# A change to a kernel

A Trainium2 kernel in raw Bass. Each change is traced through the code before it is run; then its result is given, and at the end why.

## The inputs

From the reference program:

~~~python
D_MODEL = 1024
BATCH = 1
SEQ = 256
DEPTH = 1
HEAD_DIM = 64
Q_BLOCK = 128
N_BRANCH = 4
BRANCH_WIDTH = 256
MOBA_HEADS = 4
MOBA_BLOCK = 256
MOBA_TOPK = 3
DIFF_HEADS = 4
DIFF_QK_DIM = 32
DIFF_V_DIM = 2 * DIFF_QK_DIM
SB_HEADS = 4
SWA_Q_HEADS = 4
SWA_KV_HEADS = 2
SWA_WINDOW = 128
REL_BUCKETS = 32
REL_MAX_DIST = 128
N_BIAS_HEADS = MOBA_HEADS + DIFF_HEADS + SWA_Q_HEADS
N_GROUPS = 4
EXPERTS_PER_GROUP = 8
N_EXPERTS = N_GROUPS * EXPERTS_PER_GROUP
EXPERT_TOPK = 2
D_EXPERT = 512
MOE_BLOCK = 128
NORM_EPS = 1e-6
MOBA_COLS = 3 * MOBA_HEADS * HEAD_DIM
DIFF_COLS = DIFF_HEADS * (4 * DIFF_QK_DIM + DIFF_V_DIM)
SB_COLS = 3 * SB_HEADS * HEAD_DIM
SWA_COLS = (SWA_Q_HEADS + 2 * SWA_KV_HEADS) * HEAD_DIM
IN_COLS = MOBA_COLS + DIFF_COLS + SB_COLS + SWA_COLS
kernel_name = "hybrid_gated_moba_diff_stickbreak_swa_hmoe"
_drawn_inputs = setup_inputs
def setup_inputs(seed: int = 0) -> dict:
    key = jax.random.key(seed)
    ks = jax.random.split(key, 24)
    def nrm(k, shape, scale):
        return jax.random.normal(k, shape, jnp.float32) * scale
    return {
        "x": nrm(ks[0], (BATCH, SEQ, D_MODEL), 1.0),
        "rel_bias": nrm(ks[1], (REL_BUCKETS, N_BIAS_HEADS), 0.5),
        "g_mix": 1.0 + nrm(ks[2], (DEPTH, D_MODEL), 0.02),
        "w_in": nrm(ks[3], (DEPTH, D_MODEL, IN_COLS), D_MODEL ** -0.5),
        "diff_lq1": nrm(ks[4], (DEPTH, DIFF_QK_DIM), 0.1),
        "diff_lk1": nrm(ks[5], (DEPTH, DIFF_QK_DIM), 0.1),
        "diff_lq2": nrm(ks[6], (DEPTH, DIFF_QK_DIM), 0.1),
        "diff_lk2": nrm(ks[7], (DEPTH, DIFF_QK_DIM), 0.1),
        "diff_subln": 1.0 + nrm(ks[8], (DEPTH, DIFF_V_DIM), 0.02),
        "swa_sinks": nrm(ks[9], (DEPTH, SWA_Q_HEADS), 1.0),
        "w_gate": nrm(ks[10], (DEPTH, N_BRANCH, D_MODEL, D_MODEL), D_MODEL ** -0.5),
        "w_br": nrm(ks[11], (DEPTH, N_BRANCH, BRANCH_WIDTH, D_MODEL), BRANCH_WIDTH ** -0.5),
        "w_o": nrm(ks[12], (DEPTH, D_MODEL, D_MODEL), D_MODEL ** -0.5),
        "g_ffn": 1.0 + nrm(ks[13], (DEPTH, D_MODEL), 0.02),
        "w_route_group": nrm(ks[14], (DEPTH, D_MODEL, N_GROUPS), D_MODEL ** -0.5),
        "b_route_group": nrm(ks[15], (DEPTH, N_GROUPS), 0.01),
        "w_route_expert": nrm(ks[16], (DEPTH, D_MODEL, N_EXPERTS), D_MODEL ** -0.5),
        "b_route_expert": nrm(ks[17], (DEPTH, N_EXPERTS), 0.01),
        "w1": nrm(ks[18], (DEPTH, N_EXPERTS, D_MODEL, D_EXPERT), D_MODEL ** -0.5),
        "w3": nrm(ks[19], (DEPTH, N_EXPERTS, D_MODEL, D_EXPERT), D_MODEL ** -0.5),
        "w2": nrm(ks[20], (DEPTH, N_EXPERTS, D_EXPERT, D_MODEL), D_EXPERT ** -0.5),
        "g_final": 1.0 + nrm(ks[21], (D_MODEL,), 0.02),
    }
def setup_inputs(seed=0):
    import zlib
    import numpy as np
    out = dict(_drawn_inputs(seed))
    spreads = {}
    factors = {'diff_subln': 9.782,
     'swa_sinks': 45.652,
     'b_route_group': 64.0,
     'b_route_expert': 4.767,
     'g_final': 7.523,
     'g_ffn': 3.242}
    for name, (base, spread) in spreads.items():
        noise = np.random.default_rng([zlib.crc32(name.encode()), seed]).standard_normal(out[name].shape)
        drawn = base * np.exp(spread * noise) if base else spread * noise
        out[name] = jnp.asarray(drawn.astype(out[name].dtype))
    for name, factor in factors.items():
        out[name] = (out[name] * factor).astype(out[name].dtype)
    return out
~~~

## The kernel

This version passes the check below. Parts that the changes do not touch are left out, as marked.

~~~python
from contextlib import ExitStack
import concourse.bass as bass
from concourse import mybir
F32 = mybir.dt.float32
F32R = mybir.dt.float32r
BF16 = mybir.dt.bfloat16
I32 = mybir.dt.int32
ALU = mybir.AluOpType
ACT = mybir.ActivationFunctionType
AX = mybir.AxisListType.X
P = 128
TOK = 256
NT = TOK // P
D = 1024
KD = D // P
HD = 64
EPS = 1e-6
BANK = 512
NEG = 1.0e30
C_ID, C_SLOT, C_IOTA = 0, 128, 192
C_GE, C_ONE, C_DIAG, C_W = 232, 360, 488, 872
CAP = 64
NG, EPG = 4, 8
NE = NG * EPG
DE = 512
CE = DE // P
PAIRS = NE // 2
BLOCKS = TOK // CAP
UNIT = 4096
RING, RING1 = 10, 5
EXPERT_SLOTS = (0, 8, 9, 1, 2, 3, 5, 4, 6, 7)
PAIR_UNITS = 6
# ... lines 33 to 40 stand in the diff
QK = dict(Aq=0, Ak=2, Bq1=4, Bq2=5, Bk1=6, Bk2=7, Cq=8, Ck=10, Dq=12, Dk=14)
V_AT = [0, 256, 512, 768]
LAM_INIT = 0.2
LAST_ORDER = (0, 2, 1, 3)
def projection_blocks():
    s64, s32 = HD ** -0.5, 32 ** -0.5
# ... lines 47 to 57 left out
def hybrid_decoder_layer(nc, a, out):
# ... lines 59 to 68 left out
    with ExitStack() as ctx:
        at = [16512]
        def place(name, shape, dt=F32, offset=None):
            size = 2 if dt == BF16 else 4
            for n in shape[1:]:
                size *= n
            if offset is None:
                offset = at[0]
                at[0] += (size + 31) // 32 * 32
            return nc.alloc_sbuf_tensor_at(name, list(shape), dt, offset=offset)
        sem = lambda name: ctx.enter_context(nc.semaphore(name))
        bank = [ctx.enter_context(nc.psum_tensor(f"bank{i}", [P, BANK], F32)) for i in range(8)]
# ... lines 81 to 84 left out
        gfin = place("gfin", [P, D], offset=cst_at + 4 * C_GE)
# ... lines 86 to 97 left out
        y_hi = place("y_hi", [P, D], F32R, offset=x_at)
        y_lo = place("y_lo", [P, D], F32R, offset=x_at + 4 * D)
# ... lines 100 to 102 left out
        hk_2 = place("hk_2", [P, NT, KD, P], BF16, offset=hk_at + 2 * NT * D)
        hT_at = at[0]
        hT_hi = place("hT_hi", [P, KD, TOK], F32R)
        h2T = place("h2T", [P, KD, TOK], offset=hT_at)
        xT = place("xT", [P, KD, P], offset=hT_at)
        hid = place("hid", [P, DE], offset=hT_at + 4 * D)
        hidT = place("hidT", [P, CE, P], offset=hT_at + 4 * D + 4 * DE)
        merged = hk[:].rearrange("p t k q -> p t (k q)")
        wr = place("wr", [P, KD, NG + NE])
        gmix = place("gmix", [P, KD])
# ... lines 113 to 119 stand in the diff
        warm = scalars[:, 2:3]
        nm = place("nm", [P, 2, 2, 2])
        lsum = place("lsum", [P, 2, 2, 2])
        esink = place("esink", [P, 2, 2])
        shared = at[0]
        ring_at = 229344 - RING * UNIT * 4
        units = [place(f"unit{s}", [P, UNIT], offset=ring_at + 4 * UNIT * ((s + 3) % RING)) for s in range(RING)]
        low = [place(f"low{s}", [P, KD, BANK], F32R, offset=ring_at + 4 * UNIT * (s + 3)) for s in range(RING1)]
        slot_at = lambda s: ring_at + 4 * UNIT * (s + 3)
        br_low = [place(f"br_low{s}", [P, 2, D], F32R, offset=slot_at(s)) for s in range(RING1)]
        br_high = [place(f"br_high{s}", [P, 2, D], F32R, offset=slot_at(s) + 2 * UNIT) for s in range(RING1)]
        high = [place(f"high{i}", [P, KD, BANK], F32R, offset=ring_at + 4 * UNIT * (RING1 + i + 3)) for i in range(2)]
        xg = place("xg", [P, NT, D], offset=ring_at + 4 * UNIT * 9)
# ... lines 133 to 149 left out
        bias = place("bias", [P, 12, TOK])
# ... lines 151 to 158 left out
        pickT = place("pickT", [P, NT, P], F32R)
# ... lines 160 to 179 left out
        flag = place("flag", [P, 1], I32)
        assert at[0] <= ring_at
        rest = place("rest", [P, NT, KD, P], offset=ring_at)
        dram_vec = nc.dram_tensor("dram_vec", (12, MAP), F32, kind="Internal").ap()
        ident = cst[:, C_ID:C_ID + P]
        at_or_after = cst[:, C_GE:C_GE + P]
        ones = cst[:, C_ONE:C_ONE + P]
        slot_no = cst[:, C_SLOT:C_SLOT + CAP]
# ... lines 188 to 194 stand in the diff
        s_last = [sem(f"s_last{i}") for i in range(len(LAST_PIECES))]
        def split_count(xi, k):
            return 4 + 2 * (xi - 1) + k // 4 + 1 if xi else k // 2 + 1
        def parts(xi, piece):
            u = where[split[xi]]
            size = 4 if xi else 2
            ks = slice(size * piece, size * piece + size)
            cols = slice(BANK - TOK, BANK) if split[xi] == ("in", 5, 0) else slice(0, BANK)
            w = units[u % RING1][:].rearrange("p (k n) -> p k n", k=KD)
            return w[:, ks, cols], high[xi % 2][:, ks, cols], low[u % RING1][:, ks, cols]
# ... lines 205 to 211 left out
        def high_part(act, xi, piece):
# ... lines 213 to 216 left out
            if split[xi] == ("in", 4, 0):
                act.wait_ge(s["queries"], 16 * 4)
            part_free(act, xi)
            w, hi, lo = parts(xi, piece)
            nc.scalar.activation(hi, w, ACT.Copy).then_inc(s["high"], 1)
        def low_part(eng, ops, xi, piece):
            eng.wait_ge(s["high"], split_count(xi, (4 if xi else 2) * piece))
            w, hi, lo = parts(xi, piece)
            ops.tensor_tensor(lo, w, hi.bitcast(F32), ALU.subtract).then_inc(s["low"], 1)
# ... lines 226 to 232 left out
        main, over = moe_sems("moe"), moe_sems("over")
        s_over_unit = [sem(f"s_over_unit{i}") for i in range(PAIR_UNITS)]
# ... lines 235 to 237 left out
        def slot_of(n):
            return EXPERT_SLOTS[n % RING]
        def unit_value(n, i=0):
            k = slot_of(n)
            first = EXPERT_SLOTS.index(k)
            return i * (16 * PAIR_UNITS * STEP // RING) + 16 * (slot_uses[k] + (n - first) // RING + 1)
        def free_of(n, i=0):
            p, r = divmod(n, PAIR_UNITS)
            p = i * STEP + p
            return ((main["A"], p + 1), (main["B"], p + 1), (main["Y"], 2 * p + 2))[r // 2]
        def expert_source(r, expert):
            w = (a["w1"], a["w3"], a["w2"])[r // 2]
            e = expert + r % 2
            rows = CE if r >= 4 else KD
# ... lines 252 to 257 stand in the diff
            return b + 1 + (c if b == D_ else 0)
        def branch_bank(b, j):
            return bank[(6, 7, 2, 3)[j] if b == D_ else 6 + j % 2]
        block = ctx.enter_context(nc.Block())
        @block.sync
        def _(sp):
            sp.dma_start(x[:, 0, :], a["x"][0, 0:P, :]).then_inc(s_x[0], 16)
            sp.dma_start(cst[:, 0:C_GE], a["constants"][:, 0:C_GE]).then_inc(s["cst"], 16)
            sp.dma_start(x[:, 1, :], a["x"][0, P:TOK, :]).then_inc(s_x[1], 16)
            sp.dma_start(gmix[:], a["g_mix"][0].rearrange("(p k) -> p k", k=KD)).then_inc(s["cst"], 16)
            def small_loads():
                sp.dma_start(cst[:, C_GE:], a["constants"][:, C_GE:]).then_inc(s["tri"], 16)
# ... lines 270 to 293 left out
            for u, (kind, i, n) in enumerate(stream):
                if u >= RING1:
                    released(u - RING1)
                dst = units[u % RING1]
                if kind == "in":
                    wide = min(BANK, 2816 - BANK * i)
                    src = w_in[:, :, BANK * i:BANK * i + wide]
                    dst = dst[:].rearrange("p (k n) -> p k n", k=KD)[:, :, BANK - wide:]
                    if i == 4:
# ... lines 303 to 306 left out
                        src, dst = src[:, :, 0:TOK], dst[:, :, 0:TOK]
                elif kind == "gate":
                    src = a["w_gate"][0, i].rearrange("(p k) n -> p k n", k=KD)[:, :, BANK * n:BANK * (n + 1)]
                    dst = dst[:].rearrange("p (k n) -> p k n", k=KD)
                elif kind == "br":
                    src = a["w_br"][0, i].rearrange("(c p) n -> p c n", p=P)
                    dst = dst[:, 0:2 * D].rearrange("p (c n) -> p c n", c=2)
                else:
                    src = w_o[:, :, BANK * i:BANK * (i + 1)]
                    dst = dst[:].rearrange("p (k n) -> p k n", k=KD)
                if u == 0:
                    sp.dma_start(dst[:, 0:4, :], src[:, 0:4, :]).then_inc(s["first_half"], 16)
                    dst, src = dst[:, 4:, :], src[:, 4:, :]
                sp.dma_start(dst, src).then_inc(s_unit[u % RING1], 16)
                if u == 1:
                    small_loads()
            def load_expert_unit(n, i=0, loop=False):
# ... lines 324 to 333 left out
                else:
                    sp.wait_ge(*free_of(n - RING, i))
                p, r = divmod(n, PAIR_UNITS)
                sp.dma_start(unit_view(slot_of(n), r), expert_source(r, (i * STEP + p) * 2)).then_inc(s_unit[slot_of(n)], 16)
            head = 2 * PAIR_UNITS
            for n in range(RING):
                load_expert_unit(n)
            for half in range(2):
                for n in (RING, RING + 1):
                    if half == 0:
                        sp.wait_ge(s["half_up"], 1)
                    else:
                        sp.wait_ge(*free_of(n - RING))
                    part = (slice(None), slice(2 * half, 2 * half + 2), slice(None))
                    r = n % PAIR_UNITS
                    dst, src = unit_view(slot_of(n), r)[part], expert_source(r, 2)[part]
                    sp.dma_start(dst, src).then_inc(s_unit[slot_of(n)] if half else s["early"], 16)
            assert head == RING + 2
            span = STEP * PAIR_UNITS
            with sp.Fori(0, LOOPS) as i:
# ... lines 354 to 369 stand in the diff
                sp.wait_ge(main["Y"], 2 * PAIRS)
                with sp.Fori(0, BLOCKS - 1) as b:
                    with sp.Fori(0, PAIRS) as p:
                        sp.wait_ge(over["comb"], b * PAIRS + p + 1)
                        for r in range(PAIR_UNITS):
                            sp.dma_start(unit_view(r, r), expert_source(r, p * 2)).then_inc(s_over_unit[r], 16)
                sp.wait_ge(over["comb"], (BLOCKS - 1) * PAIRS + 1)
            for t in range(NT):
                for n in range(2):
                    sp.wait_ge(*((s[("half0", "half1")[t]], 1) if n == 0 else (s["scaled"], t + 1)))
                    cols = slice(n * BANK, (n + 1) * BANK)
                    sp.dma_start(out[0, t * P:(t + 1) * P, cols], xg[:, t, cols]).then_inc(s["stored"], 16)
            sp.wait_ge(s["stored"], 16 * 2 * NT)
        @block.gpsimd
        def _(pool):
# ... lines 385 to 387 left out
            pool.dma_start(bias[:], bass.AP(dram_vec.tensor, 0, [[1, P], [MAP, 12], [1, TOK]])).then_inc(s["biasT"], 16)
            for b in range(4):
                u, w, hi, lo = branch_parts(b)
                pool.wait_ge(s["brh"], b + 1)
                nc.gpsimd.tensor_tensor(lo, w, hi.bitcast(F32), ALU.subtract).then_inc(s["brl"], 1)
# ... lines 393 to 395 left out
            for t in range(NT):
                for n in range(2):
                    pool.wait_ge(s["hkh"], 2 * t + n + 1)
                    to = (rest, hk_3)[n][:, t, :, :]
                    nc.gpsimd.tensor_tensor(to, rest[:, t, :, :], (hk_1, hk_2)[n][:, t, :, :],
                                            ALU.subtract).then_inc(s["hkl"], 1)
            pool.wait_ge(s["xg"], 1)
            pool.wait_ge(s["rs"], NT + 1)
            nc.gpsimd.tensor_scalar(xg[:, 0, 0:BANK], xg[:, 0, 0:BANK], rs[:, 0:1], None, ALU.mult).then_inc(s["half0"], 1)
        @block.scalar
        def _(act):
            chain = [0]
            def link(ins):
                chain[0] += 1
                ins.then_inc(s["chain_a"], 1)
                act.wait_ge(s["chain_a"], chain[0])
# ... lines 412 to 421 left out
            def block_out(i):
                unit, col, kind, to, scale = blocks[i]
                src = bank[i % 8][:, 0:TOK]
# ... lines 425 to 430 left out
            for j in range(4):
                act.wait_ge(s["tr1"], j + 1)
                for k in (2 * j, 2 * j + 1):
                    last = nc.scalar.activation(hT_hi[:, k, :], bank[4 + j][:, (k % 2) * TOK:(k % 2 + 1) * TOK], ACT.Copy,
                                                scale=gmix[:, k:k + 1])
# ... lines 436 to 442 left out
            for u in range(6):
                for i in range(ends[u - 1] if u else 0, ends[u]):
                    if i % 2 == 0:
                        act.wait_ge(s["proj"], i + 1)
                        dst, src, scale = block_out(i)
# ... lines 448 to 450 left out
            def exponentials(st):
# ... lines 452 to 454 left out
                if b == D_:
                    act.wait_ge(s["norm"], h + 1)
                    for t in range(NT):
                        nc.scalar.activation(esink[:, par, t:t + 1], sinks[:, h:h + 1], ACT.Exp,
                                             bias=nm[:, par, 0, t:t + 1])
# ... lines 460 to 465 left out
                for mp in range(2 if b == B_ else 1):
                    for t, (c0, c1) in enumerate(TILE_COLS):
                        last = nc.scalar.activation(pr[:, mp, c0:c1], pr[:, mp, c0:c1], ACT.Exp, scale=-1.0,
                                                    bias=nm[:, par, mp, t:t + 1], accum_out=lsum[:, par, mp, t:t + 1])
# ... lines 470 to 488 left out
            for st in range(16):
# ... lines 490 to 505 left out
                if st in (3, 7, 11, 13):
                    u, w, hi, lo = branch_parts(st // 4)
                    arrived(act, u)
                    nc.scalar.activation(hi, w, ACT.Copy).then_inc(s["brh"], 1)
# ... lines 510 to 515 left out
                nc.scalar.activation(sig[:, t, n * BANK:(n + 1) * BANK], bank[4 + st % 2][:], ACT.Tanh,
                                     scale=0.5).then_inc(s["tanh"], 1)
                if st == 7:
                    act.wait_ge(s["bsq"], 1)
                    nc.scalar.activation(lsum[:].rearrange("p a b t -> p (a b t)"), lsum[:].rearrange("p a b t -> p (a b t)"),
                                         ACT.Sqrt, bias=eps, scale=1.0 / HD).then_inc(s["brms"], 1)
# ... lines 522 to 525 left out
            for j in range(4):
                t, i = divmod(j, 2)
                act.wait_ge(s["mTps"], j + 1)
                nc.scalar.activation(hT_hi[:, 4 * i:4 * i + 4, t * P:(t + 1) * P],
                                     bank[j][:].rearrange("p (k t) -> p k t", k=4), ACT.Copy, scale=0.5).then_inc(s["mTh"], 1)
            link(nc.scalar.activation(warm, unit1, ACT.Sqrt))
            def second_part(t):
                act.wait_ge(s["hkl"], 2 * t + 1)
                nc.scalar.activation(hk_2[:, t, :, :], rest[:, t, :, :], ACT.Copy).then_inc(s["hkh"], 1)
            for t in range(NT):
                act.wait_ge(s["x1"], t + 1)
                link(nc.scalar.activation(squared_row[:], x[:, t, :], ACT.Square, accum_out=ss[:, t:t + 1]))
                nc.scalar.activation(rs[:, t:t + 1], ss[:, t:t + 1], ACT.Sqrt, bias=eps, scale=1.0 / D).then_inc(s["rms"], 1)
                if t == 1:
                    second_part(0)
                act.wait_ge(s["rs"], t + 1)
                link(nc.scalar.activation(rest[:, t, :, :], x[:, t, :].rearrange("p (q k) -> p k q", k=KD), ACT.Copy,
                                          scale=rs[:, t:t + 1]))
                nc.scalar.activation(hk_1[:, t, :, :], rest[:, t, :, :], ACT.Copy).then_inc(s["hkh"], 1)
            act.wait_ge(s["eg"], 1)
            nc.scalar.activation(eg[:], ge[:], ACT.Exp).then_inc(s["e2"], 1)
# ... lines 547 to 575 stand in the diff
                        q = b * PAIRS + p
# ... lines 577 to 595 stand in the diff
        def _(dve):
            chain = [0]
            def link(ins):
                chain[0] += 1
                ins.then_inc(s["chain_d"], 1)
                dve.wait_ge(s["chain_d"], chain[0])
            def squares(t, junk):
                nc.vector.tensor_tensor_reduce(out=junk, in0=x[:, t, :], in1=x[:, t, :], scale=1.0, scalar=0.0,
                                               op0=ALU.mult, op1=ALU.add, accum_out=ss[:, t:t + 1]).then_inc(s["sums"], 1)
            def normalise(t, n, done):
                dve.wait_ge(s["rms"], n)
                link(nc.vector.reciprocal(rs[:, t:t + 1], rs[:, t:t + 1]))
                nc.vector.tensor_scalar(hk[:, t, :, :], x[:, t, :].rearrange("p (q k) -> p k q", k=KD),
                                        rs[:, t:t + 1], None, ALU.mult).then_inc(done, 1)
            for tile, value in ((eps, EPS), (unit1, 1.0), (warm, 1.0)):
                nc.vector.memset(tile, value).then_inc(s["warm"], 1)
# ... lines 612 to 626 left out
            dve.wait_ge(s["table"], 1)
            nc.vector.tensor_tensor(dvec[:], bank[7][0:12, 0:MAP], bmask[:], ALU.add).then_inc(s["dvec"], 1)
            dve.wait_ge(s["tri"], 16)
            nc.vector.tensor_scalar(before_bf[:], at_or_after, -1.0, 1.0, ALU.mult, ALU.add).then_inc(s["bf"], 1)
            nc.vector.memset(ones_bf[:], 1.0).then_inc(s["bf"], 1)
            link(nc.vector.tensor_tensor(lqk[:, :, 0, :], lqk[:, :, 0, :], lqk[:, :, 1, :], ALU.mult))
            nc.vector.tensor_reduce(lam[:, 0:2], lqk[:, :, 0, :], AX, ALU.add).then_inc(s["lamx"], 1)
# ... lines 634 to 639 left out
            def block_out(i):
                unit, col, kind, to, scale = blocks[i]
                src = bank[i % 8][:, 0:TOK]
# ... lines 643 to 647 left out
            for u in range(6):
                for i in range(ends[u - 1] if u else 0, ends[u]):
                    if i % 2:
                        dve.wait_ge(s["proj"], i + 1)
                        dst, src, scale = block_out(i)
# ... lines 653 to 656 left out
            def biased(par, mp, src, table):
                for t, (c0, c1) in enumerate(TILE_COLS):
                    keys = bias[:, table, 127::-1] if t == 0 else bias[:, table, 255::-1]
                    last = nc.vector.tensor_tensor_reduce(out=prob[par][:, mp, c0:c1], in0=src[:, c0:c1], in1=keys,
                                                          scale=1.0, scalar=4.0 * NEG, op0=ALU.add, op1=ALU.min,
                                                          accum_out=nm[:, par, mp, t:t + 1])
# ... lines 663 to 722 left out
            rms = lsum[:].rearrange("p a b t -> p (a b t)")
# ... lines 724 to 743 left out
            def merge(b, j):
                n, t = divmod(LAST_ORDER[j] if b == D_ else j, 2)
                cols = slice(n * BANK, (n + 1) * BANK)
# ... lines 747 to 801 left out
            def add_product(t, n):
                dve.wait_ge(s["wo"], 2 * n + t + 1)
                cols = slice(n * BANK, (n + 1) * BANK)
# ... lines 805 to 872 left out
            def turned_picks(z, p, first=False):
                dve.wait_ge(z["STp"], p + 1)
                if not first:
                    dve.wait_ge(z["comb"], p)
                    dve.wait_ge(z["hid"], p)
                V.tensor_copy(pickT[:].rearrange("p t q -> p (t q)"), bank[6][:, 0:TOK]).then_inc(z["ST"], 1)
                V.tensor_tensor_reduce(out=gate_sum[:].rearrange("p t g c -> p (t g c)"), in0=bank[6][:, TOK:TOK + 12],
                                       in1=own_gate[:].rearrange("p t g c -> p (t g c)"), scale=1.0, scalar=0.0,
                                       op0=ALU.mult, op1=ALU.add, accum_out=slot_gate[:]).then_inc(z["gs"], 1)
            def gathered(z, p, first=False):
                for half in range(2):
# ... lines 884 to 886 left out
                    V.tensor_tensor(xT[:, 4 * half:4 * half + 4, :],
                                    bank[6 + half][:].rearrange("p (k q) -> p k q", k=4),
                                    gffn[:, 4 * half:4 * half + 4].unsqueeze(2).broadcast_to([P, 4, P]),
                                    ALU.mult).then_inc(z["xT"], 1)
            def hidden(z, p, first=False):
# ... lines 892 to 896 left out
                V.scalar_tensor_tensor(out=hid[:], in0=sg[:], scalar=slot_gate[:], in1=bank[5][:],
                                       op0=ALU.mult, op1=ALU.mult).then_inc(z["hid"], 1)
            def outputs(z, p, first=False):
                if not first:
                    dve.wait_ge(z["comb"], p)
                for n in range(2):
                    dve.wait_ge(z["yh"], 2 * p + n + 1)
                    cols = slice(n * BANK, (n + 1) * BANK)
                    V.tensor_tensor(y_lo[:, cols], bank[6 + n][:], y_hi[:, cols].bitcast(F32),
                                    ALU.subtract).then_inc((z["y0"], z["y1"])[n], 1)
            def experts(p, first=False, last=False):
                gates_of_pair(main, p, p, first)
                turned_picks(main, p, first)
                if not last:
                    picks(main, p + 1, p + 1)
# ... lines 912 to 918 stand in the diff
            gathered(main, 0, first=True)
            dve.wait_ge(s["e2"], 2)
            link(V.tensor_reduce(m[:, 2, :], eg[:], AX, ALU.add))
            link(V.reciprocal(m[:, 2, :], m[:, 2, :]))
            link(V.tensor_scalar(m[:, 7, :], m[:, 6, :], 1.0, None, ALU.add))
            link(V.reciprocal(m[:, 7, :], m[:, 7, :]))
            link(V.tensor_tensor(m[:, 8, :], m[:, 7, :], m[:, 2, :], ALU.mult))
            link(V.tensor_tensor(m[:, 9, :], m[:, 8, :], m[:, 6, :], ALU.mult))
            link(V.tensor_tensor(gate[:], oh1[:], t32(m[:, 8, :]), ALU.mult))
            link(V.tensor_tensor(ce[:], oh2[:], t32(m[:, 9, :]), ALU.mult))
            link(V.tensor_tensor(gate[:], gate[:], ce[:], ALU.add))
            link(V.tensor_copy(gate3[:, :, :, 0], gate[:]))
            link(V.tensor_tensor(gate[:], gate[:], gate3[:, :, :, 0], ALU.subtract))
            link(V.tensor_copy(gate3[:, :, :, 1], gate[:]))
            link(V.tensor_tensor(gate3[:, :, :, 2], gate[:], gate3[:, :, :, 1], ALU.subtract))
            experts(0, first=True)
            experts(1)
# ... lines 936 to 945 stand in the diff
                    V.tensor_scalar(slot[:], slot[:], -float(CAP), None, ALU.add).then_inc(s_over_slot, 1)
                    with dve.Fori(0, PAIRS) as p:
                        q = b * PAIRS + p
                        dve.wait_ge(over["comb"], q + 1)
                        dve.wait_ge(s_over_slot, b + 1)
                        picks(over, q, p, first=True)
                        gates_of_pair(over, q, p, first=True)
                        turned_picks(over, q, first=True)
                        gathered(over, q, first=True)
# ... lines 955 to 970 stand in the diff
        def _(pe):
            mm = nc.tensor.matmul
            pe.wait_ge(s["cst"], 32)
            for t in range(NT):
                pe.wait_ge(s["hk"], t + 1)
                for k in range(KD):
                    c = (k % 2) * TOK + t * P
# ... lines 978 to 980 left out
            def three(dst, a_hi, a_lo, b_hi, b_lo, first, last):
                mm(dst, a_hi, b_hi, start=first, stop=False)
                mm(dst, a_hi, b_lo, start=False, stop=False)
                return mm(dst, a_lo, b_hi, start=False, stop=last)
            def project(i, t, ks):
                u, col, kind, to, scale = blocks[i]
                hi, lo = high[u % 2], low[u % RING1]
                dst = bank[i % 8]
# ... lines 989 to 1007 left out
            mm(bank[7][0:12, 0:MAP], relb[:], onehot[:], start=True, stop=True).then_inc(s["table"], 1)
# ... lines 1009 to 1031 left out
            def scores(st):
# ... lines 1033 to 1036 left out
                for i, (qb, kb, r) in enumerate(maps):
                    dst = bank[i if b == B_ else st % 2]
# ... lines 1039 to 1059 left out
            def middle(st):
# ... lines 1061 to 1063 left out
                if st // 4 == C_BR:
                    mm(bank[2][:, 0:MAP], at_or_after, prob[st % 2][:, 1, :], start=True, stop=False, skip_group_check=True)
                    last = mm(bank[2][:, P:TOK], ones, prob[st % 2][:, 1, TOK:MAP], start=False, stop=True,
                              skip_group_check=True)
# ... lines 1068 to 1093 left out
            def branch(b, j, halves=range(2)):
# ... lines 1095 to 1102 left out
                rows, cols = slice(t * P, (t + 1) * P), slice(n * BANK, (n + 1) * BANK)
# ... lines 1104 to 1178 left out
            for t in range(NT):
                for n in range(2):
                    last = mm(bank[2 * t + n][:], ident, x[:, t, n * BANK:(n + 1) * BANK], start=True, stop=False,
                              skip_group_check=True)
# ... lines 1183 to 1205 left out
            def up(w, z, p, slots, here, first=False):
                if not first:
                    pe.wait_ge((z["hT"], z["ST"])[w], p)
                for k in range(KD):
# ... lines 1210 to 1216 left out
                    if k == 3 and w == 0 and z is main and first:
                        last.then_inc(s["half_up"], 1)
                last.then_inc((z["A"], z["B"])[w], 1)
            def turn_hidden(z, p):
                pe.wait_ge(z["hid"], p + 1)
                for c in range(CE):
                    c_th = hid[:].rearrange("p (q c) -> p c q", c=CE)[:, c, :]
                    last = nc.tensor.transpose(bank[4][:, c * P:(c + 1) * P], c_th, ident)
                last.then_inc(z["hTp"], 1)
            def turn_picks(z, p):
                pe.wait_ge(z["Pw"], p + 1)
                for t in range(NT):
                    mm(bank[6][:, t * P:(t + 1) * P], pick[:, t, :], ident_bf[:], start=True, stop=True)
# ... lines 1230 to 1239 stand in the diff
                    here(4, step)
                    for g in range(2):
                        rhs = units[slots[4 + g]][:].rearrange("p (c n) -> p c n", c=CE)
                        last = mm(bank[6 + n][g * CAP:(g + 1) * CAP, :], hidT[:, c, g * CAP:(g + 1) * CAP],
# ... lines 1244 to 1269 stand in the diff
                            pe.wait_ge(s_unit[slots[q]], unit_value(n0 + q, i))
                        if n0 + r == RING:
                            pe.wait_ge(s["early"], 32)
                up(0, main, p, slots, here, first)
                if not first:
# ... lines 1275 to 1292 stand in the diff
            experts(0, 0, first=True)
            experts(1, 1)
            with pe.Fori(0, LOOPS) as i:
# ... lines 1296 to 1305 stand in the diff
                        q = b * PAIRS + p
                        slots = list(range(PAIR_UNITS))
                        def here(r, step):
                            for w in (r, r + 1) if step == 0 else ():
                                pe.wait_ge(s_over_unit[w], 16 * q + 16)
                        pe.wait_ge(over["P"], q + 1)
# ... lines 1312 to 1360 left out
~~~

## The check

Each version is built for the chip and then run in the instruction-level simulator with its race detector on. The run must end, and the outputs must be finite and agree with the reference within bounds. A version can fail by a data race, a semaphore race, a deadlock, NaN or inf, wrong values, a read of memory that it has not written, or a refusal by the build. The simulator fills memory that was never written with NaN and refuses most reads of bytes that still belong to an earlier tile.

## Change 1, to the kernel above

~~~diff
--- before.py
+++ after.py
@@ -33,8 +33,11 @@
 PEEL = 2
 STEP = 5
 LOOPS = 2
-LAST_PIECES = ((0, 0, 0, 4), (0, 0, 4, 8), (2, 0, 0, 4), (2, 0, 4, 6), (2, 0, 6, 8),
-               (4, 0, 0, 4), (4, 1, 0, 2), (4, 1, 2, 4))
+LAST_PIECES = ((1, 0, 0, 0, 4), (1, 0, 0, 4, 8), (1, 2, 0, 0, 8), (1, 4, 0, 0, 4), (1, 4, 1, 0, 4),
+               (0, 0, 0, 0, 2), (0, 0, 0, 2, 4), (0, 0, 0, 4, 8), (0, 2, 0, 0, 4), (0, 2, 0, 4, 6), (0, 2, 0, 6, 8),
+               (0, 4, 0, 0, 4), (0, 4, 1, 0, 2), (0, 4, 1, 2, 3), (0, 4, 1, 3, 4))
+PIECED = 2
+LAST_COLS = (slice(0, BANK), slice(BANK, BANK + TOK), slice(BANK + TOK, D))
 MAP = 3 * P
 TILE_COLS = [(0, P), (P, MAP)]
 A_, B_, C_BR, D_ = range(4)
@@ -113,7 +116,7 @@
         gffn = place("gffn", [P, KD])
         lam = place("lam", [P, 8])
         ss = place("ss", [P, 2])
-        ss4 = place("ss4", [P, 2, 2])
+        ss4 = place("ss4", [P, 2, 3])
         rs = place("rs", [P, 2])
         scalars = place("scalars", [P, 3])
         eps, unit1 = scalars[:, 0:1], scalars[:, 1:2]
@@ -188,7 +191,7 @@
         names = """cst small wr late scratch biasT hk tr1 dvec lamx lame proj projA projD scores sread norm probs
             maps logs ptps dd pt gate tanh pv oev bsq brms ob oTps oTs br mrg first_half bf x1 x2 squared
             half0 half1 scaled rs h2T hkh hkl total mTps mTh mTl hTh hTl high low wo h2ps lg_ps eg sums e2 asg
-            pos flag stored warm table tri absorbed oTh brh brl xg half_up early queries chain_a chain_d rms"""
+            pos flag redo stored warm table tri absorbed oTh brh brl xg half_up early queries chain_a chain_d rms"""
         s = {n: sem("s_" + n) for n in names.split()}
         s_x = [sem(f"s_rows{t}") for t in range(NT)]
         s_unit = [sem(f"s_unit{i}") for i in range(RING)]
@@ -252,6 +255,11 @@
             return w[0, bass.ds(e, 1)].rearrange("e (p k) n -> p (e k) n", p=P, k=rows)
         def unit_view(k, r):
             return units[k][:].rearrange("p (k n) -> p k n", k=(CE if r >= 4 else KD))
+        def banked(first, cols):
+            n = cols.start // BANK
+            return bank[first + n][:, cols.start - n * BANK:cols.stop - n * BANK]
+        def last_bank(piece):
+            return banked(6, LAST_COLS[piece]) if piece < 2 else bank[5][:, 0:TOK]
         def turned_part(b, c):
             return bank[c][:, 0:TOK] if b == D_ else bank[7][:, c * TOK:(c + 1) * TOK]
         def halves_turned(b, c):
@@ -354,16 +362,17 @@
                 for n in range(head, head + span):
                     load_expert_unit(n, i, loop=True)
             count = PAIRS * PAIR_UNITS
-            for n in range(head + LOOPS * span, count - PAIR_UNITS):
+            for n in range(head + LOOPS * span, count - PIECED * PAIR_UNITS):
                 load_expert_unit(n)
-            for i, (r, n_half, k0, k1) in enumerate(LAST_PIECES):
-                cols = slice(n_half * BANK, (n_half + 1) * BANK)
-                for n in (count - PAIR_UNITS + r, count - PAIR_UNITS + r + 1):
-                    sp.wait_ge(*free_of(n - RING))
-                    dst, src = unit_view(slot_of(n), r), expert_source(r, PAIRS * 2 - 2 + n % 2)
-                    sp.dma_start(dst[:, k0:k1, cols], src[:, k0:k1, cols]).then_inc(s_last[i], 16)
             sp.wait_ge(s["pos"], 1)
             sp.dma_start(gfin[:], a["g_final"].partition_broadcast(P)).then_inc(s["late"], 16)
+            for i, (before_last, r, n_half, k0, k1) in enumerate(LAST_PIECES):
+                cols = slice(n_half * BANK, (n_half + 1) * BANK)
+                n0 = count - (before_last + 1) * PAIR_UNITS + r
+                for n in (n0, n0 + 1):
+                    sp.wait_ge(*free_of(n - RING))
+                    dst, src = unit_view(slot_of(n), r), expert_source(r, PAIRS * 2 - 2 - 2 * before_last + n % 2)
+                    sp.dma_start(dst[:, k0:k1, cols], src[:, k0:k1, cols]).then_inc(s_last[i], 16)
             sp.wait_ge(s["flag"], 1)
             crowded = sp.value_load(flag[0:1, 0:1])
             with sp.If(crowded > CAP):
@@ -547,29 +556,43 @@
             second_part(1)
             act.wait_ge(s["eg"], 2)
             nc.scalar.activation(m[:, 6, :], m[:, 5, :], ACT.Exp).then_inc(s["e2"], 1)
-            def experts(z, p, first=False):
+            def experts(z, p, first=False, last=False):
                 act.wait_ge(z["A"], p + 1)
                 if not first:
                     act.wait_ge(z["hid"], p)
                 nc.scalar.activation(sg[:], bank[4][:], ACT.Silu).then_inc(z["sg"], 1)
+                if last:
+                    link(nc.scalar.activation(warm, warm, ACT.Sqrt))
                 act.wait_ge(z["hTp"], p + 1)
                 if not first:
                     act.wait_ge(z["Y"], 2 * p)
                 nc.scalar.activation(hidT[:].rearrange("p c q -> p (c q)"), bank[4][:], ACT.Copy).then_inc(z["hT"], 1)
                 if not first:
                     act.wait_ge(z["comb"], p)
-                for n in range(2):
-                    act.wait_ge(z["Y"], 2 * p + n + 1)
-                    nc.scalar.activation(y_hi[:, n * BANK:(n + 1) * BANK], bank[6 + n][:], ACT.Copy).then_inc(z["yh"], 1)
+                if not last:
+                    for n in range(2):
+                        act.wait_ge(z["Y"], 2 * p + n + 1)
+                        nc.scalar.activation(y_hi[:, n * BANK:(n + 1) * BANK], bank[6 + n][:], ACT.Copy).then_inc(z["yh"], 1)
+            def first_half_squared(done):
+                for t in range(NT):
+                    nc.scalar.activation(merged[:, t, 0:BANK], bank[2 * t][:], ACT.Square,
+                                         accum_out=ss4[:, t, 0:1]).then_inc(done, 1)
             experts(main, 0, first=True)
             experts(main, 1)
             with act.Fori(0, LOOPS) as i:
                 for j in range(STEP):
                     experts(main, i * STEP + PEEL + j)
-            for p in range(PEEL + LOOPS * STEP, PAIRS):
+            for p in range(PEEL + LOOPS * STEP, PAIRS - 1):
                 experts(main, p)
             act.wait_ge(s["flag"], 1)
             crowded = act.value_load(flag[0:1, 0:1])
+            experts(main, PAIRS - 1, last=True)
+            for piece, cols in enumerate(LAST_COLS):
+                act.wait_ge(main["Y"], 2 * PAIRS - 1 + piece)
+                nc.scalar.activation(y_hi[:, cols], last_bank(piece), ACT.Copy).then_inc(main["yh"], 1)
+                if piece == 0:
+                    act.wait_ge(s["total"], NT)
+                    first_half_squared(s["squared"])
             with act.If(crowded > CAP):
                 with act.Fori(0, BLOCKS - 1) as b:
                     with act.Fori(0, PAIRS) as p:
@@ -577,19 +600,19 @@
                         act.wait_ge(over["comb"], q + 1)
                         experts(over, q, first=True)
                 act.wait_ge(over["comb"], (BLOCKS - 1) * PAIRS + 1)
+                first_half_squared(s["redo"])
             link(nc.scalar.activation(warm, warm, ACT.Sqrt))
-            for t in range(NT):
-                act.wait_ge(s["total"], t + 1)
-                nc.scalar.activation(merged[:, t, 0:BANK], bank[2 * t][:], ACT.Square,
-                                     accum_out=ss4[:, t, 0:1]).then_inc(s["squared"], 1)
-            for t in range(NT):
-                act.wait_ge(s["total"], NT + t + 1)
-                nc.scalar.activation(merged[:, t, BANK:], bank[2 * t + 1][:], ACT.Square,
-                                     accum_out=ss4[:, t, 1:2]).then_inc(s["squared"], 1)
-                act.wait_ge(s["squared"], NT + t + 1)
-                act.wait_ge(s["sums"], t + 2)
-                nc.scalar.activation(rs[:, t:t + 1], ss4[:, t, 1:2], ACT.Sqrt, bias=ss[:, t:t + 1],
-                                     scale=1.0 / D).then_inc(s["rms"], 1)
+            for piece in (1, 2):
+                for t in range(NT):
+                    cols = LAST_COLS[piece]
+                    act.wait_ge(s["total"], NT * piece + t + 1)
+                    nc.scalar.activation(merged[:, t, cols], banked(2 * t, cols), ACT.Square,
+                                         accum_out=ss4[:, t, piece:piece + 1]).then_inc(s["squared"], 1)
+                    if piece == 2:
+                        act.wait_ge(s["squared"], NT * piece + t + 1)
+                        act.wait_ge(s["sums"], 1 + NT + t + 1)
+                        nc.scalar.activation(rs[:, t:t + 1], ss4[:, t, 2:3], ACT.Sqrt, bias=ss[:, t:t + 1],
+                                             scale=1.0 / D).then_inc(s["rms"], 1)
             act.wait_ge(s["rs"], NT + 2)
             nc.scalar.activation(xg[:, 1, 0:BANK], xg[:, 1, 0:BANK], ACT.Copy, scale=rs[:, 1:2]).then_inc(s["half1"], 1)
         @block.vector
@@ -912,7 +935,7 @@
                 hidden(main, p, first)
                 if not last:
                     gathered(main, p + 1)
-                outputs(main, p, first)
+                    outputs(main, p, first)
             picks(main, 0, 0, first=True)
             link(V.tensor_reduce(most[:], bank[5][:, NT * NE:(NT + 1) * NE], AX, ALU.max))
             V.tensor_copy(flag[:], most[:]).then_inc(s["flag"], 1)
@@ -936,10 +959,23 @@
             with dve.Fori(0, LOOPS) as i:
                 for j in range(STEP):
                     experts(i * STEP + PEEL + j)
-            for p in range(PEEL + LOOPS * STEP, PAIRS):
-                experts(p, last=(p == PAIRS - 1))
+            for p in range(PEEL + LOOPS * STEP, PAIRS - 1):
+                experts(p)
             dve.wait_ge(s["flag"], 1)
             crowded = dve.value_load(flag[0:1, 0:1])
+            experts(PAIRS - 1, last=True)
+            def first_half_weighted(done):
+                for t in range(NT):
+                    V.tensor_tensor(xg[:, t, 0:BANK], bank[2 * t][:], gfin[:, 0:BANK], ALU.mult).then_inc(done, 1)
+            dve.wait_ge(main["comb"], PAIRS - 1)
+            for piece, cols in enumerate(LAST_COLS):
+                dve.wait_ge(main["yh"], 2 * PAIRS - 1 + piece)
+                V.tensor_tensor(y_lo[:, cols], last_bank(piece), y_hi[:, cols].bitcast(F32),
+                                ALU.subtract).then_inc((main["y0"], main["y1"], main["y1"])[piece], 1)
+                if piece == 0:
+                    dve.wait_ge(s["late"], 16)
+                    dve.wait_ge(s["total"], NT)
+                    first_half_weighted(s["xg"])
             with dve.If(crowded > CAP):
                 with dve.Fori(0, BLOCKS - 1) as b:
                     dve.wait_ge(over["comb"], b * PAIRS + 1)
@@ -955,16 +991,19 @@
                         hidden(over, q, first=True)
                         outputs(over, q, first=True)
                 dve.wait_ge(over["comb"], (BLOCKS - 1) * PAIRS + 1)
-            dve.wait_ge(s["late"], 16)
+                first_half_weighted(s["redo"])
+                dve.wait_ge(s["redo"], 2 * NT)
+            dve.wait_ge(s["squared"], NT)
+            link(V.tensor_scalar(ss[:], ss4[:, :, 0], 1.0 / D, EPS, ALU.mult, ALU.add))
             for t in range(NT):
-                dve.wait_ge(s["squared"], t + 1)
-                V.tensor_scalar(ss[:, t:t + 1], ss4[:, t, 0:1], 1.0 / D, EPS, ALU.mult, ALU.add).then_inc(s["sums"], 1)
-                V.tensor_tensor(xg[:, t, 0:BANK], bank[2 * t][:], gfin[:, 0:BANK], ALU.mult).then_inc(s["xg"], 1)
+                dve.wait_ge(s["squared"], NT + t + 1)
+                V.scalar_tensor_tensor(out=ss[:, t:t + 1], in0=ss4[:, t, 1:2], scalar=1.0 / D, in1=ss[:, t:t + 1],
+                                       op0=ALU.mult, op1=ALU.add).then_inc(s["sums"], 1)
             for t in range(NT):
                 dve.wait_ge(s["rms"], 2 * NT + t + 1)
                 V.reciprocal(rs[:, t:t + 1], rs[:, t:t + 1]).then_inc(s["rs"], 1)
                 dve.wait_ge(s["rs"], NT + t + 1)
-                dve.wait_ge(s["squared"], NT + t + 1)
+                dve.wait_ge(s["squared"], 2 * NT + t + 1)
                 V.scalar_tensor_tensor(out=xg[:, t, BANK:], in0=bank[2 * t + 1][:], scalar=rs[:, t:t + 1], in1=gfin[:, BANK:],
                                        op0=ALU.mult, op1=ALU.mult).then_inc(s["scaled"], 1)
         @block.tensor
@@ -1230,10 +1269,26 @@
                     last = mm(bank[6][:, TOK + 6 * t:TOK + 6 * t + 6], pick[:, t, :],
                               pair_gate[:, t, :, :].rearrange("p g c -> p (g c)"), start=True, stop=True)
                 last.then_inc(z["STp"], 1)
-            def down(z, p, slots, here, part=(0, 2 * CE), fresh=True):
-                if part[0] == 0:
-                    pe.wait_ge(z["hT"], p + 1)
-                for step in range(*part):
+            def down_last(z, p, slots, here, piece, cs):
+                cols = LAST_COLS[piece]
+                for c in cs:
+                    here(4, (piece > 0) * CE + c)
+                    for g in range(2):
+                        rhs = units[slots[4 + g]][:].rearrange("p (c n) -> p c n", c=CE)
+                        last = mm(last_bank(piece)[g * CAP:(g + 1) * CAP, :], hidT[:, c, g * CAP:(g + 1) * CAP],
+                                  rhs[:, c, cols], start=(c == 0), stop=(c == CE - 1))
+                if c == CE - 1:
+                    last.then_inc(z["Y"], 1)
+            def combine_last(z, p, piece):
+                cols = LAST_COLS[piece]
+                pe.wait_ge((z["y0"], z["y1"], z["y1"])[piece], p + max(piece, 1))
+                for t in range(NT):
+                    mm(banked(2 * t, cols), pickT[:, t, :], y_hi[:, cols], start=False, stop=False, skip_group_check=True)
+                    mm(banked(2 * t, cols), pickT[:, t, :], y_lo[:, cols], start=False, stop=True,
+                       skip_group_check=True).then_inc(s["total"], 1)
+            def down(z, p, slots, here, fresh=True):
+                pe.wait_ge(z["hT"], p + 1)
+                for step in range(2 * CE):
                     n, c = divmod(step, CE)
                     if c == 0 and fresh:
                         pe.wait_ge(z["xT"], 2 * p + 3 + n)
@@ -1244,26 +1299,23 @@
                                   rhs[:, c, n * BANK:(n + 1) * BANK], start=(c == 0), stop=(c == CE - 1))
                     if c == CE - 1:
                         last.then_inc(z["Y"], 1)
-            def combine(z, p, stop=False, halves=range(2)):
+            def combine(z, p):
                 pe.wait_ge(z["ST"], p + 1)
-                for n in halves:
+                for n in range(2):
                     pe.wait_ge((z["y0"], z["y1"])[n], p + 1)
                     cols = slice(n * BANK, (n + 1) * BANK)
                     for t in range(NT):
                         mm(bank[2 * t + n][:], pickT[:, t, :], y_hi[:, cols], start=False, stop=False, skip_group_check=True)
-                        last = mm(bank[2 * t + n][:], pickT[:, t, :], y_lo[:, cols], start=False, stop=stop,
+                        last = mm(bank[2 * t + n][:], pickT[:, t, :], y_lo[:, cols], start=False, stop=False,
                                   skip_group_check=True)
-                        if stop:
-                            last.then_inc(s["total"], 1)
-                if not stop and n == 1:
-                    last.then_inc(z["comb"], 1)
-            def experts(p, base, i=0, first=False, last=False):
+                last.then_inc(z["comb"], 1)
+            def experts(p, base, i=0, first=False, before_last=None):
                 n0 = base * PAIR_UNITS
                 slots = [slot_of(n0 + r) for r in range(PAIR_UNITS)]
                 def here(r, step):
-                    if last:
-                        for piece, (matrix, n_half, k0, k1) in enumerate(LAST_PIECES):
-                            if r == matrix and step == CE * n_half + k0:
+                    if before_last is not None:
+                        for piece, (pair, matrix, n_half, k0, k1) in enumerate(LAST_PIECES):
+                            if pair == before_last and r == matrix and step == CE * n_half + k0:
                                 pe.wait_ge(s_last[piece], 32)
                     elif step == 0:
                         for q in (r, r + 1):
@@ -1275,18 +1327,26 @@
                     combine(main, p - 1)
                 turn_picks(main, p)
                 up(1, main, p, slots, here, first)
-                if not last:
+                if before_last != 0:
                     gather(main, p + 1, 0)
                 turn_hidden(main, p)
-                if not last:
+                if before_last != 0:
                     gather(main, p + 1, 1)
                     down(main, p, slots, here)
                 else:
+                    pe.wait_ge(main["hT"], p + 1)
                     pe.wait_ge(main["gs"], p + 1)
-                    down(main, p, slots, here, (0, 2 * CE - 2), fresh=False)
-                    combine(main, p, stop=True, halves=[0])
-                    down(main, p, slots, here, (2 * CE - 2, 2 * CE), fresh=False)
-                    combine(main, p, stop=True, halves=[1])
+                    down_last(main, p, slots, here, 0, range(CE))
+                    down_last(main, p, slots, here, 1, range(2))
+                    down_last(main, p, slots, here, 2, range(2))
+                    pe.wait_ge(main["ST"], p + 1)
+                    combine_last(main, p, 0)
+                    down_last(main, p, slots, here, 1, range(2, CE - 1))
+                    down_last(main, p, slots, here, 2, range(2, CE - 1))
+                    down_last(main, p, slots, here, 1, range(CE - 1, CE))
+                    down_last(main, p, slots, here, 2, range(CE - 1, CE))
+                    combine_last(main, p, 1)
+                    combine_last(main, p, 2)
             for half in range(2):
                 gather(main, 0, half, first=True)
             pe.wait_ge(s["flag"], 1)
@@ -1296,10 +1356,12 @@
                 for j in range(STEP):
                     experts(i * STEP + PEEL + j, PEEL + j, i)
             for p in range(PEEL + LOOPS * STEP, PAIRS):
-                experts(p, p, last=(p == PAIRS - 1))
+                experts(p, p, before_last=(PAIRS - 1 - p if p >= PAIRS - PIECED else None))
             crowded = pe.value_load(flag[0:1, 0:1])
             with pe.If(crowded > CAP):
-                pe.wait_ge(s["total"], 4)
+                pe.wait_ge(s["total"], 3 * NT)
+                pe.wait_ge(s["squared"], NT)
+                pe.wait_ge(s["xg"], NT)
                 pe.nop().then_inc(over["comb"], 1)
                 with pe.Fori(0, BLOCKS - 1) as b:
                     with pe.Fori(0, PAIRS) as p:
~~~

### Trace

1. Hunks, in order.
- `LAST_PIECES` grows to 15 entries with a pair field; `PIECED = 2`; `LAST_COLS` is 0:512, 512:768, 768:1024.
- `ss4` becomes [P,2,3], a few bytes.
- New semaphore `redo`.
- `banked` and `last_bank`: bank 6, bank 7[0:256], bank 5[0:256].
- Sync: pieced loads for pairs 14 and 15; the `gfin` load moves ahead of them.
- Scalar: `experts(last)`, three `y_hi` pieces, early squares of banks 0 and 2 into `merged`, a new tail waiting on `total`, `squared`, `sums`.
- Vector: three `y_lo` pieces, early `xg` products from banks 0 and 2, a new tail on `ss`, `sums`, `rms`.
- Tensor: `down_last`, `combine_last`, simplified `down` and `combine`, `here` with `before_last`, more waits in the crowded branch.

2. Loads. head = 12 and LOOPS*span = 60, so the plain loop covers n = 72..83 (pairs 12, 13). Pieces for pair 14 use n = 84..89 and for pair 15 n = 90..95.
The `free_of(n - 10)` waits are:
- 84: B >= 13
- 86: Y >= 26
- 88: A >= 14
- 90: B >= 14
- 92: Y >= 28
- 94: A >= 15

The last needs `up(0)` of pair 14, which needs pieces 0 and 1, already issued. No cycle. n and n-10 share a slot by `EXPERT_SLOTS[n % RING]`. Each `s_last[i]` gets 32 from two units, and `here` waits for 32.

3. Piece steps. Pair 14: matrix 0 at steps 0, 4; matrix 2 at 0; matrix 4 at 0, 4; `down` visits `here(4, step)` for 0..7. Pair 15: matrix 4 at 0, 4, 6, 7. `down_last` calls `here(4, (piece > 0) * CE + c)`, so pieces 1 and 2 hit 4 at c=0, 6 at c=2 and 7 at c=3. The load's columns 512:1024 cover both. The calls from `up` are left out; its k range of 0..7 fits the starts.

4. `gfin` moved. Earlier the load could run once A >= 15; now once A >= 13, still after `pos`. Work of the steady loop would also have been live after A >= 15 (picks for pair 15, for example), so no extra reader is visible. The exact overlap lies in left-out lines.

5. PSUM for the last pair. Piece 2 writes bank 5 after `pe.wait_ge(main["hT"], p + 1)`. That follows `hTp`, which follows `hid`, whose instruction read bank 5. Bank 6 is protected by `gs`. Could a `start` clear another open group? Pieces 0, 1, 2 lie in banks 6, 7, 5, and g = 0 and 1 occupy different quadrants, so each clear stays in its own group.

6. Counts of the last pair. After pair 14, Y = 30, yh = 30, comb = 15 once combined. Pieces raise Y to 31, 32, 33. Scalar waits `2 * PAIRS - 1 + piece` = 31, 32, 33, and Vector waits the same on yh. y0 becomes 16; y1 becomes 16, then 17. `combine_last` waits `p + max(piece, 1)` = 16, 16, 17. `total` reaches 2, 4, 6. These agree.

7. Early first half. Scalar waits `s["total"], NT`, then squares bank 0 and bank 2. Vector waits `late` and the same `total`, then `first_half_weighted` reads bank 0 and bank 2. Previously `dve.wait_ge(s["squared"], t + 1)` stood before the product. Does anything now separate the two reads? Nothing printed does. The Trainium skill's PSUM page says two engines on one bank and quadrant collide, reads against reads included. So there is a possible bank conflict; whether the detector treats two reads as a conflict is not shown.

8. Crowded branch. `merged` is a view of `hk`, and `hk_2` lies inside it at `hk_at + 2 * NT * D`. The early squares write `merged[:, t, 0:BANK]` before the over-path gathers, which may read `hk_1`, whose placement is left out. This matters only if some expert has over 64 of 256 tokens; the average is 16, so the branch is probably not taken.

9. Tail on `squared`. Increments: 2 early, 2 for piece 1, 2 for piece 2. Vector waits 2, then 3 and 4, then 5 and 6. Scalar's own wait is `NT * 2 + t + 1` = 5, 6. Consistent.

10. Tail on `sums`. In the old code Vector increments `sums` once per t and Scalar waits `t + 2`, that is 2 and 3. For those waits to order the `ss` write before Scalar's read as bias, the value before the tail must be 1. A larger base would leave the read of `ss[:, 0:1]` unordered, yet the old code passes a race detector. The `squares` calls are left out, but this fixes the base at 1.

11. New tail. The first instruction is `link(V.tensor_scalar(ss[:], ...))`; `link` increments `chain_d`, not `sums`. Then for t = 0 and 1 one `scalar_tensor_tensor` each does `.then_inc(s["sums"], 1)`. So `sums` goes 1, 2, 3 and stops. Scalar waits `act.wait_ge(s["sums"], 1 + NT + t + 1)`: 4 at t=0, 5 at t=1. Could another increment supply the difference? The changed code adds none, and left-out lines are common to both versions. A base of 2 would still fall short at t=1. Only a base of 3 works, and then the old waits of 2 and 3 would have been empty.

12. Consequence at t=0. Scalar stops before the `rs` Sqrt, so `rms` stays at 4. Vector waits `s["rms"], 2 * NT + t + 1` = 5 before its reciprocal. Pool waits `rs` at 3, and Sync waits `half0`. No engine can move, and no further `sums` increment lies ahead of Vector's wait. This holds whichever way the crowded branch goes.

13. Operands. `ss4[:, :, 0]` into `ss[:]` is [P,2] to [P,2]. `ss4[:, t, 1:2]` with `ss[:, t:t+1]` is [P,1], in SBUF, and `link` makes `ss` complete before the update. The Scalar `warm` Sqrt is linked. Nothing illegal shows.

14. Weighing. The `sums` count is short on every schedule, given the base the old waits imply, so a hang in the final normalisation is forecast. The read-against-read conflict on banks 0 and 2 comes earlier in time and is the main rival, if the checker counts it. Corrupted `hk` in the crowded branch is a distant third.

Verdict before the run: it deadlocks (chance of passing: 5 in 100).

### Result

The version failed with a data race.

~~~text
PsumBankConflict: PSUM bank conflict (core 0): Activation READ(bank0) and the earlier DVE READ(bank0) both use PSUM bank 0, partitions 0-31, and nothing orders them: the earlier instruction is DVE instruction #464 and engine Activation is only synchronized with DVE instructions through #463.
Prior Instruction I-2115 : DVE TensorTensor wait:S[s_total]>=2 out=[dt.float32@xg_107_set:[[2048, 128], [1, 512]]] in=[dt.float32@bank0_set:[[512, 128], [1, 512]], dt.float32@gfin_50_set:[[1024, 128], [1, 512]]] op=AluOpType.mult  update:S[s_xg]++1
Current Instruction I-1115 : ACT Activation wait:S[s_total]>=2 out=[dt.float32@hk_61_set:[[2048, 128], [1, 512]], dt.float32@ss4_74_set:[[6, 128], [1, 1]]] in=[dt.float32@bank0_set:[[512, 128], [1, 512]], 0, 1, 0] func=ActivationFunctionType.Square  update:S[s_squared]++1
~~~

## Trying a fix

Step 7: Activation I-1115 and DVE I-2115 both read bank 0 behind only `s_total`>=2. DVE must wait for the squares, also before `redo`. Two further mends: piece 1's squares against `combine_last(main, p, 2)` in banks 1 and 3, and step 11's `sums` count.

~~~diff
--- before.py
+++ after.py
@@ -606,10 +606,10 @@
                 for t in range(NT):
                     cols = LAST_COLS[piece]
-                    act.wait_ge(s["total"], NT * piece + t + 1)
+                    act.wait_ge(s["total"], NT * 2 + t + 1)
                     nc.scalar.activation(merged[:, t, cols], banked(2 * t, cols), ACT.Square,
                                          accum_out=ss4[:, t, piece:piece + 1]).then_inc(s["squared"], 1)
                     if piece == 2:
                         act.wait_ge(s["squared"], NT * piece + t + 1)
-                        act.wait_ge(s["sums"], 1 + NT + t + 1)
+                        act.wait_ge(s["sums"], t + 2)
                         nc.scalar.activation(rs[:, t:t + 1], ss4[:, t, 2:3], ACT.Sqrt, bias=ss[:, t:t + 1],
                                              scale=1.0 / D).then_inc(s["rms"], 1)
@@ -975,5 +975,5 @@
                 if piece == 0:
                     dve.wait_ge(s["late"], 16)
-                    dve.wait_ge(s["total"], NT)
+                    dve.wait_ge(s["squared"], NT)
                     first_half_weighted(s["xg"])
             with dve.If(crowded > CAP):
@@ -992,4 +992,5 @@
                         outputs(over, q, first=True)
                 dve.wait_ge(over["comb"], (BLOCKS - 1) * PAIRS + 1)
+                dve.wait_ge(s["redo"], NT)
                 first_half_weighted(s["redo"])
                 dve.wait_ge(s["redo"], 2 * NT)
~~~

`squared` at 2 follows both squares and, through Scalar, both `total` increments, so each first-half bank has one reader. `total` at 5 and 6 puts the other squares behind the last matmul into banks 1 and 3; those matmuls need no later square, so no cycle arises. `sums` at 2 and 3 fits a base of 1, likely from left-out lines. The moved `gfin` load and the early `merged` writes remain the main risks. Chance of passing: 80 in 100.

The patched version passed the check.

The pass bears out the ordering of the first-half reads and the counts on the path it took; no chip ran it, and no run tested the piece 1 or `sums` mend alone. The fault is cured: each first-half bank still has two readers, now one after the other. One wait for NT squares orders more than `t + 1` would, and each piece 1 square now waits for piece 2's matmuls into its own bank. The `sums` base of 1 rests on left-out lines; whether the crowded branch ran is not shown.

## Why change 1 failed

The deciding rule is on the Trainium skill's PSUM page: two engines must not be in one bank and quadrant at once, reads against reads included. A count that releases both engines orders neither behind the other.

In the passing kernel, `dve.wait_ge(s["squared"], t + 1)` stood before the same products. The change lost it when it moved them.

A chip can be harmed too: the page reports error 1004 and wrong read data, and a shared release makes overlap likely.

The trace in hindsight. Step 7 found the exact pair and the removed wait, then left open "whether the detector treats two reads as a conflict". The PSUM page it had just cited was enough to call it a fault on the chip. The check's text does not name bank conflicts; the result shows that the check counts this one as a data race.

Step 14 wrongly forecast the hang as the failure and ranked the conflict as a rival, although the printed order has piece 0 ahead of the final normalisation: the run reaches these reads before any `sums` wait of the tail.

Step 9 checked the counts of `squared` but not the banks. Pieces 1 and 2 share banks 1 and 3, so Scalar's squares at `total` 3 and 4 could meet the matmuls of `combine_last(main, p, 2)`. That is a conflict by the code's order; no run showed it alone.

Steps 10 to 12 hold as arithmetic, and the patched version's `t + 2` fits a base of 1. The hang is therefore likely a later fault, though not run alone.

The hazard of step 8 remains in form, since the early squares are still issued before the crowded branch; the pass clears it only if that branch ran, which is not shown.

To carry over. When a PSUM read moves and loses its wait on another engine's read of that bank, count read against read in one bank and quadrant as a conflict unless something else orders the two. Rank it by its place in the program ahead of a hang that lies later.
